# A change to a kernel

A Trainium2 kernel in raw Bass. Each change is traced through the code before it is run; then its result is given, and at the end why.

## The inputs

From the reference program:

~~~python
D_MODEL = 1024
BATCH = 1
SEQ = 256
DEPTH = 2
ATT_HEADS = 8
ATT_HEAD_DIM = 64
ATT_WIDTH = ATT_HEADS * ATT_HEAD_DIM
DILATED_PATTERNS = ((128, 1), (512, 4), (2048, 16))
ATT_BLOCK = 128
ROPE_THETA = 500000.0
ROPE_DIM = ATT_HEAD_DIM // 4
MLSTM_HEADS = 4
MLSTM_HEAD_DIM = 128
MLSTM_WIDTH = MLSTM_HEADS * MLSTM_HEAD_DIM
MLSTM_CHUNK = 64
CONV_WIDTH = 4
FORGET_BIAS = 3.0
D_FF = 4 * D_MODEL
NORM_EPS = 1e-6
COL_AQ = 0
COL_AK = COL_AQ + ATT_WIDTH
COL_AV = COL_AK + ATT_WIDTH
COL_MQ = COL_AV + ATT_WIDTH
COL_MK = COL_MQ + MLSTM_WIDTH
COL_MV = COL_MK + MLSTM_WIDTH
COL_MO = COL_MV + MLSTM_WIDTH
COL_MI = COL_MO + MLSTM_WIDTH
COL_MF = COL_MI + MLSTM_HEADS
COL_GA = COL_MF + MLSTM_HEADS
COL_GB = COL_GA + D_MODEL
D_IN = COL_GB + D_MODEL
N_BRANCH = 4
BRANCH_W = 256
GM_GROUPS = 4
GM_CHUNK = 128
GM_GD = BRANCH_W // GM_GROUPS
POOL_WINDOWS = (2, 4, 8, 16)
POOL_GD = BRANCH_W // len(POOL_WINDOWS)
ATT_HEADS_2 = 4
ATT_HD = BRANCH_W // ATT_HEADS_2
IDX_HD = 32
def setup_inputs(seed=0):
    out = dict(first_inputs(seed))
    for name, value in second_inputs(seed + 1).items():
        if name != "x":
            out[name + "_2"] = value
    return out
def setup_inputs(seed=0):
    import zlib
    import numpy as np
    out = dict(_drawn_inputs(seed))
    spreads = {}
    factors = {'gm_v_g_2': 3.214, 'conv_ln_b_2': 4.981, 'conv_b_2': 3.331, 'conv_ln_g_2': 2.841}
    for name, (base, spread) in spreads.items():
        noise = np.random.default_rng([zlib.crc32(name.encode()), seed]).standard_normal(out[name].shape)
        drawn = base * np.exp(spread * noise) if base else spread * noise
        out[name] = __import__('jax').numpy.asarray(drawn.astype(out[name].dtype))
    for name, factor in factors.items():
        out[name] = (out[name] * factor).astype(out[name].dtype)
    return out
~~~

## The kernel

This version passes the check below. Parts that the changes do not touch are left out, as marked.

~~~python
import math
from contextlib import ExitStack
import numpy as np
import concourse.bass as bass
from concourse import mybir
from concourse.alu_op_type import AluOpType as ALU
F32, F32R, I32 = mybir.dt.float32, mybir.dt.float32r, mybir.dt.int32
ACT = mybir.ActivationFunctionType
AX = mybir.AxisListType
P = 128
SEQ, DM, DEPTH = 256, 1024, 2
TT = SEQ // P
# ... lines 13 to 18 left out
MH, MD = 4, 128
RH = 8
# ... lines 21 to 23 left out
BW, BH, BD = 256, 4, 64
# ... lines 25 to 28 left out
FF_B = 11
# ... lines 30 to 36 stand in the diff
    def __init__(self, sem, per, start=0):
        self.sem, self.per, self.start = sem, per, start
    def at(self, layer, n):
        return layer * self.per + (self.start + n)
# ... lines 41 to 44 left out
        self.sem, self.per, self.n = sem, per, 0
# ... lines 46 to 48 left out
    def at(self, layer, later=0):
        return layer * self.per + (self.n - later)
# ... lines 51 to 62 left out
def last(ap, n):
    return ap.unsqueeze(len(ap.shape)).broadcast_to([*ap.shape, n])
# ... lines 65 to 82 left out
def split_high(k, act, st, layer, c, trips=0):
# ... lines 84 to 86 left out
    act.activation(k.w_hi[:, s, :], k.raw[:, s, :], ACT.Copy).then_inc(k.hi_ready, 1)
# ... lines 88 to 106 left out
def f_chunk(k, pe, c, banks, rows, act, pairs_ready=None):
# ... lines 108 to 110 left out
    for bank, kts in zip(banks, rows):
        for n in range(2):
            out = k.ps[:, bank, n * SEQ:(n + 1) * SEQ]
            for i, kt in enumerate(kts):
                if pairs_ready is not None and n == 0 and kt % 2 == 0:
                    pe.wait_ge(k.a_ready.sem, pairs_ready(kt // 2))
# ... lines 117 to 125 left out
    for tt in range(TT):
# ... lines 127 to 135 left out
    for tt in range(TT):
# ... lines 137 to 139 left out
def norm_rstd(k, dve, ch, layer, n):
    dve.wait_ge(k.ss_ready.sem, k.ss_ready.at(layer, TT * (n + 1)))
    dve.tensor_scalar(k.var[:, 0:TT], k.ss[:, 0:TT], 0.5 / DM, 0.5 * EPS, ALU.mult, ALU.add).then_inc(ch.sem, ch.one())
# ... lines 143 to 148 left out
def norm_scale(k, act, layer, n):
    act.wait_ge(k.scaled1.sem, k.scaled1.at(layer, 2 * n + 1))
    for h in range(2):
        cols = slice(h * DM // 2, (h + 1) * DM // 2)
        act.activation(k.xs[:, 0, cols], k.x[:, 0, cols], ACT.Copy, scale=k.rstd[:, 0:1]).then_inc(k.scaled0.sem, 1)
# ... lines 154 to 172 left out
def norm_low(k, dve, layer, n, gain):
    for b in range(4):
# ... lines 175 to 180 left out
        ins.then_inc(k.a_ready.sem, 1)
def residual(k, dve, st, layer, c, n):
    for tt in range(TT):
# ... lines 184 to 192 left out
def first_block(nc, k, d, sems):
    with ExitStack() as ctx:
        def sb(name, shape, dt=F32):
            return ctx.enter_context(nc.sbuf_tensor(name, shape, dt))
# ... lines 197 to 211 stand in the diff
        cos, sin = sb("cos", [P, TT, RH]), sb("sin", [P, TT, RH])
# ... lines 213 to 226 left out
        gates = sb("a_gates", [P, 16, SEQ])
# ... lines 228 to 233 left out
        ones = sb("ones", [P, SEQ])
# ... lines 235 to 244 left out
        yH = k.mixH[:, :].rearrange("p (f n) -> p f n", f=8)
# ... lines 246 to 252 stand in the diff
        k.nT_done, k.aH_ready, k.a_ready = sig("nT_done", 8), sig("aH_ready", 8), sig("a_ready", 8)
        rope_ready, angle_ready, trig_ready = sig("rope_ready", 1), sig("angle_ready", 0), sig("trig_ready", 0)
        half_ready = sig("half_ready", 1)
        t_evicted, f_evicted = sig("t_evicted", 4), sig("f_evicted", 14)
        qkT_done, qkF_ready = sig("qkT_done", 4), sig("qkF_ready", 4)
        conv_ready, convt_ready, mqk_ready = sig("conv_ready", 2), sig("convt_ready", 2), sig("mqk_ready", 2)
        gate_ready, gexp_ready, lf_ready = sig("gate_ready", 1), sig("gexp_ready", 2), sig("lf_ready", 1)
        sc_done, max_ready, exp_ready, p_ready = sig("sc_done", 2), sig("max_ready", 2), sig("exp_ready", 2), sig("p_ready", 2)
        gr_done, rows_ready, nm_done, epre_ready, et_ready = (
            sig("gr_done", 1), sig("rows_ready", 1), sig("nm_done", 1), sig("epre_ready", 1), sig("et_ready", 1))
# ... lines 263 to 268 left out
        relu_ready, sq_ready, hidH_ready, hid_ready = (
            sig("relu_ready", FF_A), sig("sq_ready", FF_A), sig("hidH_ready", FF_A), sig("hid_ready", FF_A))
        dve_chain = sig("dve_chain", DVE_A)
        fin = sig("fin", 0)
        block = ctx.enter_context(nc.Block())
# ... lines 274 to 277 left out
        def down_chunk(j):
# ... lines 279 to 289 stand in the diff
                pool.dma_start(rows[:, :], d.rows_a[l:l + 1, :].rearrange("a n -> (a n)").partition_broadcast(P))\
                    .then_inc(row_loaded.sem, 16)
                pool.wait_ge(k.a_ready.sem, k.a_ready.at(l - 1, 8))
                pool.dma_start(par[:, :], d.par_a[l * P:(l + 1) * P, :]).then_inc(par_loaded.sem, 16)
# ... lines 294 to 299 stand in the diff
                sp.dma_start(k.x[:, tt, :], d.x[tt * P:(tt + 1) * P, :]).then_inc(k.x_loaded, 16)
            for s in range(SLOTS):
                sp.dma_start(k.raw[:, s, :], d.w_a[s]).then_inc(k.raw_loaded[s], 16)
            with sp.Fori(1, DEPTH * CA // SLOTS) as g:
# ... lines 304 to 306 left out
            for s in range(SLOTS):
                sp.wait_ge(k.lo_ready, DEPTH * CA + s - SLOTS + 1)
                sp.dma_start(k.raw[:, s, :], d.w_b[s]).then_inc(k.raw_loaded[s], 16)
        @block.scalar
        def _(act):
            act.wait_ge(k.x_loaded, 16 * TT)
            act.wait_ge(angle_ready.sem, angle_ready.at(0, 1))
# ... lines 314 to 319 stand in the diff
                norm_scale(k, act, l, 0)
                act.wait_ge(par_loaded.sem, par_loaded.at(l, 16))
                norm_high(k, act, l, 0, par[:, PA_NORM:PA_MLP])
                act.wait_ge(half_ready.sem, half_ready.at(l, 1))
                high.upto(8)
                for b in range(4):
                    act.wait_ge(qkT_done.sem, qkT_done.at(l, b + 1))
                    act.activation(qkF[:, 2 * b:2 * b + 2, :].rearrange("p f n -> p (f n)"), k.ps[:, 4 + b, :],
                                   ACT.Copy).then_inc(qkF_ready.sem, 1)
# ... lines 329 to 357 left out
                def gate_in(i):
                    c = 13 + i
                    act.wait_ge(k.chunk_done, st.results(l, c))
                    for n in range(2):
                        f = 2 * i + n
                        out = mo[:, f, :] if i < 2 else gates[:, f - 4, :]
                        ins = act.activation(out, k.ps[:, i % 2, n * SEQ:(n + 1) * SEQ], ACT.Tanh,
                                             bias=par[:, PA_BMO + f:PA_BMO + f + 1], scale=0.5)
# ... lines 366 to 373 left out
                for s in range(TT):
# ... lines 375 to 380 stand in the diff
                for tt in range(TT):
                    ins = act.activation(hn[:, tt * 512:(tt + 1) * 512], k.ps[:, 2 + tt, :], ACT.Copy)
# ... lines 383 to 403 left out
                act.activation(yH[:, 4:8, :].rearrange("p f n -> p (f n)"), hn[:, :], ACT.Copy).then_inc(ybH_ready.sem, 1)
# ... lines 405 to 410 left out
                for i in range(4):
                    high.upto(26 + i)
                    act.wait_ge(mix_ready.sem, mix_ready.at(l, i + 1))
                    act.activation(k.aH[:, 2 * i:2 * i + 2, :].rearrange("p f n -> p (f n)"), mixed[:, i % 2, :],
                                   ACT.Copy, scale=0.5).then_inc(mixH_ready.sem, 1)
# ... lines 416 to 420 left out
                def unit(j, c_up, highs, trips=0, q=0):
# ... lines 422 to 428 left out
                    act.activation(hidH[:, j % 3, :], hid_r[:, j % 3, :], ACT.Copy).then_inc(hidH_ready.sem, 1)
# ... lines 430 to 439 left out
            norm_stats(k, act, DEPTH, 0)
        @block.vector
        def _(dve):
            ch = Chain(k.pre_chain, 0)
# ... lines 444 to 450 stand in the diff
            dve.wait_ge(ch.sem, ch.at(0))
# ... lines 452 to 457 left out
            c2 = float(np.float32(np.round((two_pi - c1) * 2 ** 21) / 2 ** 21))
            c3 = float(np.float32(two_pi - c1 - c2))
# ... lines 460 to 463 left out
            pi = float(np.nextafter(np.float32(math.pi), np.float32(0)))
# ... lines 465 to 470 left out
# ... lines 471 to 476 stand in the diff
                ch = Chain(dve_chain.sem, DVE_A)
                def bias_rows(n, width=512):
                    return rows[:, n * 512:n * 512 + width]
                norm_rstd(k, dve, ch, l, 0)
                dve.wait_ge(par_loaded.sem, par_loaded.at(l, 16))
                dve.memset(z_pad[:, :, 0:CONV - 1], 0.0).then_inc(ch.sem, ch.one())
                dve.tensor_scalar(par[:, PA_BMO:PA_CW], par[:, PA_BMO:PA_CW], 0.5, None, ALU.mult).then_inc(half_ready.sem, 1)
                norm_low(k, dve, l, 0, par[:, PA_NORM:PA_MLP])
                dve.wait_ge(row_loaded.sem, row_loaded.at(l, 16))
# ... lines 486 to 563 left out
                def patterns(qt):
# ... lines 565 to 570 stand in the diff
                dve.wait_ge(gr_done.sem, gr_done.at(l, 1))
                b_row, a_row, negM, m_row = (g_rows[:, i, :] for i in range(4))
                one4 = ones[0:MH, :]
# ... lines 574 to 622 left out
                dve.tensor_tensor(hn_v, hn_v, last(y_, MD), ALU.mult).then_inc(hn_ready.sem, 1)
# ... lines 624 to 699 left out
            dve.wait_ge(k.ss_ready.sem, k.ss_ready.at(DEPTH, TT))
            ch = Chain(fin.sem, 0)
            dve.tensor_scalar(k.var[:, 0:TT], k.ss[:, 0:TT], 0.5 / DM, 0.5 * EPS, ALU.mult, ALU.add).then_inc(ch.sem, ch.one())
            dve.wait_ge(ch.sem, ch.at(0))
            rsqrt(dve, ch, 0, k.rstd[:, 0:TT], k.var[:, 0:TT], k.tmp[:, 0:TT])
            dve.wait_ge(row_loaded.sem, row_loaded.at(DEPTH, 16))
            for tt in range(TT):
                dve.scalar_tensor_tensor(k.x[:, tt, :], k.x[:, tt, :], k.rstd[:, tt:tt + 1], rows[:, 0:DM],
# ... lines 708 to 710 left out
        def _(pe):
            aop = lambda kt: (k.aH[:, kt, :], k.aL[:, kt, :])
# ... lines 713 to 718 stand in the diff
                    for half in range(2):
                        c = 2 * n + half
                        pe.wait_ge(k.lo_ready, st.count(l, c))
                        if n == 0:
                            pe.wait_ge(k.a_ready.sem, k.a_ready.at(l, 2 * half + 2))
# ... lines 724 to 878 left out
                for j in range(13, 16):
# ... lines 880 to 886 stand in the diff
OUT_OF_REACH = -3e38
TAKEN = float(np.float32(-3.3e38))
DVE_B = 201
POOL_B = 63
def second_block(nc, k, d, sems):
    with ExitStack() as ctx:
        def sb(name, shape, dt=F32):
            return ctx.enter_context(nc.sbuf_tensor(name, shape, dt))
# ... lines 895 to 911 stand in the diff
        uv = GU[:, 0:TT * 2 * BW].rearrange("p (t n) -> p t n", t=TT)
        vn = GU[:, TT * 2 * BW:].rearrange("p (t n) -> p t n", t=TT)
        pT = GU[:, :].rearrange("p (h b n) -> p h b n", h=BH, b=3)
        hid_r = GU[:, 0:2 * 512].rearrange("p (s n) -> p s n", s=2)
        y0 = sb("y0", [P, TT, BW])
        xc = y0
        qkF = sb("b_qkF", [P, 4, SEQ])
        v_tok = sb("b_v_tok", [P, TT, BH, BD + 1])
# ... lines 920 to 922 left out
        logit = rel
# ... lines 924 to 929 stand in the diff
        yb2 = sb("yb2", [P, TT, BW])
# ... lines 931 to 941 left out
        cstat = sb("cstat", [P, 4, TT])
# ... lines 943 to 945 left out
        yL = k.mixL[:, :].rearrange("p (f n) -> p f n", f=8)
# ... lines 947 to 964 stand in the diff
            sig(n, p) for n, p in (("gelu_ready", 2), ("vss_ready", 2), ("vn_ready", 1), ("gm_done", 1), ("y0_ready", 1),
                                   ("y0T_done", 1), ("y0H_ready", 1), ("y0_split", 1)))
        wi_done, wi_ready, rel_done, rel_ready = (sig(n, 1) for n in ("wi_done", "wi_ready", "rel_done", "rel_ready"))
        f_evicted, hc_ready, conv_done, pool_ready, taps_ready, conv_rest = (
            sig("f_evicted", 22), sig("hc_ready", 1), sig("conv_done", 1), sig("pool_ready", 1),
            sig("taps_ready", 1), sig("conv_rest", 1))
        ct_done, xc_ready, css_ready, cdiag_ready, lnT_done, ln_ready, lt_ready, y3_ready, y3H_ready, y3_split = (
            sig(n, 2 if n == "css_ready" else 1) for n in (
                "ct_done", "xc_ready", "css_ready", "cdiag_ready", "lnT_done", "ln_ready", "lt_ready", "y3_ready",
# ... lines 974 to 992 left out
        def down_chunk(f, j):
# ... lines 994 to 1008 stand in the diff
                for qt in range(TT):
                    n = (qt + 1) * P
                    lo = 0 if qt == 0 else P
                    skew = bass.AP(tensor=d.bias_line.tensor, offset=h * 2 * SEQ + SEQ - 1 - qt * P,
                                   ap=[[BH * 2 * SEQ - 1, P], [1, n]])
                    pool.dma_start(bias[:, 2 * e + j, lo:lo + n], skew).then_inc(bias_moved.sem, 16)
# ... lines 1015 to 1019 left out
# ... lines 1020 to 1026 stand in the diff
                pool.wait_ge(taps_ready.sem, taps_ready.at(l, 1))
                pool.wait_ge(post_ready.sem, post_ready.at(l, 1))
                pool.tensor_tensor(k.x[:, 0, :], k.x[:, 0, :], k.xs[:, 0, :], ALU.add).then_inc(k.x_new.sem, 1)
# ... lines 1030 to 1042 stand in the diff
                                                     ALU.mult, ALU.add).then_inc(ch.sem, ch.one())
# ... lines 1044 to 1088 left out
                pool.dma_start(gain_row[:, :], d.post_gains[l * 3 + 2].partition_broadcast(P)).then_inc(row_loaded.sem, 16)
                pool.wait_ge(k.a_ready.sem, k.a_ready.at(l, 12))
                pool.dma_start(par[:, :], d.par_b[bass.ds((l + 1) * P, P), :]).then_inc(par_loaded.sem, 16)
                pool.dma_start(v_gain[:, :], d.v_gain[l + 1].partition_broadcast(P)).then_inc(par_loaded.sem, 16)
# ... lines 1093 to 1095 left out
                pool.dma_start(gain_row[:, :], d.post_gains[l * 3 + 3].partition_broadcast(P)).then_inc(row_loaded.sem, 16)
                assert ch.n == POOL_B, ("pool", ch.n)
            pool.wait_ge(par_loaded.sem, par_loaded.at(DEPTH, 32))
            pool.wait_ge(row_loaded.sem, row_loaded.at(DEPTH, 16))
        @block.sync
        def _(sp):
            with sp.Fori(1, DEPTH * CB // SLOTS) as g:
                for s in range(SLOTS):
                    sp.wait_ge(k.lo_ready, g * SLOTS + (DEPTH * CA + s - SLOTS + 1))
                    sp.dma_start(k.raw[:, s, :], d.w_b[g * SLOTS + s]).then_inc(k.raw_loaded[s], 16)
            for s in range(AHEAD):
                sp.wait_ge(k.lo_ready, DEPTH * (CA + CB) + s - SLOTS + 1)
                sp.dma_start(k.raw[:, s, :], d.w_b[s]).then_inc(k.raw_loaded[s], 16)
            sp.wait_ge(k.x_new.sem, k.x_new.at(DEPTH, 2))
            for tt in range(TT):
                sp.dma_start(d.out[tt * P:(tt + 1) * P, :], k.x[:, tt, :]).then_inc(k.stored, 16)
# ... lines 1112 to 1122 stand in the diff
                    if j >= 2:
# ... lines 1124 to 1128 left out
                    act.activation(hidH[:, j % 2, :], hid_r[:, j % 2, :], ACT.Copy).then_inc(hidH_ready.sem, 1)
# ... lines 1130 to 1146 left out
            with act.Fori(0, DEPTH) as l:
# ... lines 1148 to 1150 left out
                act.wait_ge(par_loaded.sem, par_loaded.at(l, 32))
# ... lines 1152 to 1174 left out
                act.activation(flat(conv_y[:, :, :]), k.ps[:, 0, :], ACT.Tanh, scale=0.5).then_inc(f_evicted.sem, 1)
# ... lines 1176 to 1181 left out
                act.activation(flat(idxF[:, :, :]), k.ps[:, 0, :], ACT.Copy).then_inc(f_evicted.sem, 1)
                act.wait_ge(y0T_done.sem, y0T_done.at(l, 1))
                act.activation(flat(yH[:, 0:2, :]), k.ps[:, 3, :], ACT.Copy).then_inc(y0H_ready.sem, 1)
                high.upto(M0 + 9)
                for i in range(2):
                    act.wait_ge(k.chunk_done, st.results(l, M0 + 7 + i))
                    act.activation(flat(qkF[:, 2 * i:2 * i + 2, :]), k.ps[:, 1 - i, :], ACT.Copy).then_inc(f_evicted.sem, 1)
                    if i == 0:
                        act.wait_ge(rel_done.sem, rel_done.at(l, 1))
                        for h in range(IH):
# ... lines 1192 to 1198 stand in the diff
                       .then_inc(f_evicted.sem, 1)
                    high.upto(G0 + i + 3)
                def soft(qt):
                    act.wait_ge(max_ready.sem, max_ready.at(l, 2 - qt))
                    n, lo = (P, 0) if qt == 0 else (2 * P, P)
                    for h in range(BH):
# ... lines 1205 to 1223 left out
                act.activation(flat(yH[:, 4:6, :]), k.ps[:, 3, :], ACT.Copy).then_inc(y2H_ready.sem, 1)
# ... lines 1225 to 1231 left out
                act.wait_ge(lnT_done.sem, lnT_done.at(l, 1))
# ... lines 1233 to 1237 left out
                act.activation(flat(xc[:, :, :]), flat(conv_y[:, :, :]), ACT.Tanh, scale=0.5).then_inc(lt_ready.sem, 1)
                gate_in(13)
                act.wait_ge(y3_ready.sem, y3_ready.at(l, 1))
                act.activation(flat(yH[:, 6:8, :]), flat(conv_y[:, :, :]), ACT.Copy, scale=0.5).then_inc(y3H_ready.sem, 1)
# ... lines 1242 to 1250 left out
                for i in range(4):
                    high.upto(BR + 3 + i)
                    act.wait_ge(mix_ready.sem, mix_ready.at(l, i + 1))
                    act.activation(flat(k.aH[:, 2 * i:2 * i + 2, :]), gated[i % 2][0], ACT.Copy, scale=0.5)\
# ... lines 1255 to 1259 left out
                norm_high(k, act, l, 2, par[:, PB_N2:PB_DW])
                high.upto(F0[1] + 2)
                mlp(l, high, 1)
                split_ahead(split_high, k, act, st, l + 1)
# ... lines 1264 to 1271 stand in the diff
                    n = (l * 2 + f) * FF_B + q + (j + 1)
# ... lines 1273 to 1292 left out
            def post(l, ch, n, half):
                for tt in range(TT):
# ... lines 1295 to 1301 left out
                    if tt == 0:
                        dve.wait_ge(row_loaded.sem, row_loaded.at(l, 16 * (n + 1)))
# ... lines 1304 to 1313 left out
            with dve.Fori(0, DEPTH) as l:
# ... lines 1315 to 1317 left out
                dve.wait_ge(par_loaded.sem, par_loaded.at(l, 32))
# ... lines 1319 to 1325 left out
                dve.tensor_tensor(ws, ws, mid(tri, 4), ALU.mult).then_inc(ch.sem, ch.one())
# ... lines 1327 to 1329 left out
                dve.tensor_scalar(vstat[:, 1, :], vstat[:, 0, :], 0.5 / BW, 0.5 * EPS, ALU.mult, ALU.add).then_inc(ch.sem, ch.one())
# ... lines 1331 to 1397 left out
                    dve.scalar_tensor_tensor(out, src, BD ** -0.5, b, ALU.mult, ALU.add).then_inc(l_ready.sem, 1)
# ... lines 1399 to 1410 stand in the diff
                    if r == 1:
# ... lines 1412 to 1426 left out
                for qt, cols in ((1, slice(P, 3 * P)), (0, slice(0, P))):
                    v = logit[:, :, cols]
                    dve.tensor_tensor(v, v, mid(keep[:, cols], BH), ALU.add).then_inc(ch.sem, ch.one())
# ... lines 1430 to 1455 left out
                dve.tensor_reduce(cstat[:, 0, :], byt, AX.X, ALU.add).then_inc(ch.sem, ch.one())
                dve.wait_ge(ch.sem, ch.at(l))
                dve.tensor_scalar(cstat[:, 0, :], cstat[:, 0, :], -1.0 / BW, None, ALU.mult).then_inc(ch.sem, ch.one())
                dve.wait_ge(ch.sem, ch.at(l))
                for tt in range(TT):
                    ins = dve.tensor_scalar(xc[:, tt, :], byt[:, tt, :], cstat[:, 0, tt:tt + 1], None, ALU.add)
# ... lines 1462 to 1466 left out
                dve.tensor_scalar(cstat[:, 1, :], cstat[:, 1, :], 0.5 / BW, 0.5 * EPS, ALU.mult, ALU.add).then_inc(ch.sem, ch.one())
# ... lines 1468 to 1474 stand in the diff
                low.upto(M0 + 22)
                dve.wait_ge(lt_ready.sem, lt_ready.at(l, 1))
                dve.scalar_tensor_tensor(flat(conv_y[:, :, :]), flat(xc[:, :, :]), 1.0, flat(conv_y[:, :, :]), ALU.add, ALU.mult)\
# ... lines 1478 to 1480 left out
                dve.scalar_tensor_tensor(flat(yL[:, 6:8, :]), flat(conv_y[:, :, :]), 0.5, flat(yH[:, 6:8, :]).bitcast(F32),
# ... lines 1482 to 1513 left out
                norm_low(k, dve, l, 2, par[:, PB_N2:PB_DW])
# ... lines 1515 to 1520 left out
        def _(pe):
# ... lines 1522 to 1532 stand in the diff
                    pe.wait_ge(k.lo_ready, st.count(l, a_chunk(f, j), trips))
                    if j >= 2:
                        pe.wait_ge(silu_ready.sem, base + (j - 1))
                    f_chunk(k, pe, a_chunk(f, j), [2 * (j % 2)], [range(8)], aop,
                            (lambda i: k.a_ready.at(l, 8 * f + i + 1)) if j == 0 else None)
# ... lines 1538 to 1541 left out
                def down(j, trips=0, q=0):
# ... lines 1543 to 1545 left out
                    t_chunk(k, pe, down_chunk(f, j), range(2), DM, hid, t_out, j == 0, j == FF_B - 1,
# ... lines 1547 to 1553 left out
                        down(j, q * 2, q * 2)
# ... lines 1555 to 1561 stand in the diff
                norm_transpose(k, pe, l, 1)
                for half in range(2):
                    pe.wait_ge(k.lo_ready, st.count(l, M0 + half))
                    pe.wait_ge(k.a_ready.sem, k.a_ready.at(l, 4 + 2 * half + 2))
# ... lines 1566 to 1568 left out
                t_chunk(k, pe, M0 + 2, range(8), 256, aop, lambda tt, h: k.ps[:, 0, tt * BW:(tt + 1) * BW], True, True)
                pe.wait_ge(par_loaded.sem, par_loaded.at(l, 32))
# ... lines 1571 to 1594 left out
                def to_features(bank, src, by=None):
                    for f in range(2):
                        for tt in range(TT):
                            out, a = k.ps[:, bank, f * SEQ + tt * P:f * SEQ + (tt + 1) * P], src[:, tt, f * P:(f + 1) * P]
                            if by is None:
                                ins = pe.transpose(out, a, k.ident)
                            else:
                                ins = pe.matmul(out, a, by[:, tt, :], start=True, stop=True)
                    return ins
                pe.wait_ge(y0_ready.sem, y0_ready.at(l, 1))
                to_features(3, y0).then_inc(y0T_done.sem, 1)
# ... lines 1606 to 1650 left out
                to_features(3, yb2).then_inc(y2T_done.sem, 1)
                feature(19)
                pe.wait_ge(conv_done.sem, conv_done.at(l, 1))
                for tt in range(TT):
                    for f in range(2):
                        ins = pe.transpose(k.ps[:, 6, tt * BW + f * P:tt * BW + (f + 1) * P], conv_y[:, f, tt * P:(tt + 1) * P], k.ident)
                ins.then_inc(ct_done.sem, 1)
# ... lines 1658 to 1666 stand in the diff
                    j, e = g // 2, g % 2
# ... lines 1668 to 1694 left out
def tensors(nc, k, ctx):
    def sb(name, shape, dt=F32):
        return ctx.enter_context(nc.sbuf_tensor(name, shape, dt))
    k.ps = ctx.enter_context(nc.psum_tensor("ps", [P, 8, 512], F32))
    k.raw = sb("raw", [P, SLOTS, CH])
    k.w_hi, k.w_lo = sb("w_hi", [P, SLOTS, CH], F32R), sb("w_lo", [P, SLOTS, CH], F32R)
# ... lines 1701 to 1710 stand in the diff
def constants_a():
    c = np.zeros((P, KA_END), np.float32)
    t, s = np.arange(SEQ)[:, None], np.arange(SEQ)[None, :]
    dist = t - s
# ... lines 1715 to 1728 stand in the diff
def t_pack(w, width):
# ... lines 1730 to 1733 left out
def pack_first(a, l):
# ... lines 1735 to 1749 left out
    par = columns(a["norm_mix_w"][l], a["norm_mlp_w"][l], b[1536:2560], b[3072:3584], b[3592:5640],
                  a["conv_w"][l].reshape(-1), a["conv_b"][l], a["mlstm_norm_w"][l])
    rows = np.concatenate([b[0:1536], b[2560:3072], b[3584:3592]])
    return chunks, par, rows
def constants_b():
    c = np.zeros((P, KB_END), np.float32)
    c[:, KB_ID:KB_ADD] = np.eye(P)
    dist = np.arange(SEQ)[:, None] - np.arange(SEQ)[None, :]
    reach = np.where(dist >= 0, 0.0, OUT_OF_REACH).astype(np.float32)
    c[:, KB_ADD:KB_ADD + P], c[:, KB_ADD + P:KB_CNT] = reach[:P, :P], reach[P:]
    count = c[:, KB_CNT:KB_TRI].reshape(P, 2, SEQ)
# ... lines 1761 to 1772 stand in the diff
    for j in range(FF_B):
        chunks += a[j + 1:j + 2] + b[j + 1:j + 2] + dn[j:j + 1]
    return chunks
def pack_second(a, l):
# ... lines 1777 to 1788 left out
    par = np.concatenate([
# ... lines 1790 to 1795 left out
def pack(inputs):
# ... lines 1797 to 1799 left out
    gains = [a[n][l] for l in range(DEPTH) for n in ("ffn1_post_g_2", "mix_post_g_2", "ffn2_post_g_2")]
    arrays = {
        "x": a["x"][0],
        "positions": a["positions"].reshape(TT, P).T,
        "w_a": np.stack([c for chunks, _, _ in first for c in chunks]),
        "par_a": np.concatenate([par for _, par, _ in first]),
        "rows_a": np.stack([rows for _, _, rows in first]),
        "final_norm_w": a["final_norm_w"],
        "consts_a": constants_a(),
        "w_b": np.stack([c for chunks, _ in second for c in chunks]),
# ... lines 1810 to 1815 stand in the diff
    return {n: np.ascontiguousarray(v) for n, v in arrays.items()}
def program(nc, d):
    k = Names()
    with ExitStack() as ctx:
        tensors(nc, k, ctx)
        first_block(nc, k, d, ctx)
        second_block(nc, k, d, ctx)
def kernel(**inputs):
# ... lines 1824 to 1830 left out
    d.bias_line = nc.dram_tensor("bias_line", (P, BH, 2 * SEQ), F32, kind="Internal").ap()
# ... lines 1832 to 1835 left out
~~~

## The check

Each version is built for the chip and then run in the instruction-level simulator with its race detector on. The run must end, and the outputs must be finite and agree with the reference within bounds. A version can fail by a data race, a semaphore race, a deadlock, NaN or inf, wrong values, a read of memory that it has not written, or a refusal by the build. The simulator fills memory that was never written with NaN and refuses most reads of bytes that still belong to an earlier tile. The race detector takes semaphore waits and drains, with what follows from them, as order. Queue order serves between TensorE's matmuls and transposes, except in the row-tile case below; on another engine it does not order a compute instruction's write after an earlier compute instruction's read, whatever the distance. It also counts as data races, when nothing orders them, two engines on one PSUM bank and 32-partition quadrant, reads included; two matmuls from different row tiles of one tiling mode into one bank and quadrant; and two Pool instructions in which different Q7 cores both read or both write the same 16 partitions, the cores being counted from each operand's start partition. A wait on an engine's compute instruction covers its earlier compute instructions. Most reads of SBUF or PSUM bytes last written under another tensor's name are refused, padding included.

## Change 1, to the kernel above

~~~diff
--- before.py
+++ after.py
@@ -30,7 +30,8 @@
 NBR = 4
 PA_NORM, PA_MLP, PA_BQK, PA_BMO, PA_BG, PA_CW, PA_CB, PA_MN, PA_END = np.cumsum([0, 8, 8, 8, 4, 16, 32, 8, 4])
 ROWS_A = 4 * 512 + 8
-KA_ID, KA_ADD, KA_MULT, KA_CAUS, KA_SEL, KA_FREQ, KA_END = np.cumsum([0, P, 3 * P, 3 * P, 3 * P, MH * P, RH])
+KA_ID, KA_FREQ, KA_ADD, KA_MULT, KA_CAUS, KA_SEL, KA_END = np.cumsum([0, P, RH, 3 * P, 3 * P, 3 * P, MH * P])
+KB_ID, KB_ADD, KB_CNT, KB_TRI, KB_END = np.cumsum([0, P, 3 * P, 2 * SEQ, P])
 AHEAD = 2
 DVE_A = 112
 class Signal:
@@ -197,15 +198,15 @@
         def sig(name, per, start=0):
             return Signal(sems.enter_context(nc.semaphore("a_" + name)), per, start)
         st = Stream(0, CA)
-        consts = sb("a_consts", [P, int(KA_END)])
-        k.ident = consts[:, KA_ID:KA_ADD]
+        consts = k.consts
+        k.ident = consts[:, KA_ID:KA_FREQ]
         att_add = consts[:, KA_ADD:KA_MULT]
         att_mult = consts[:, KA_MULT:KA_CAUS]
         ml_add = consts[:, KA_CAUS:KA_SEL]
-        sel = consts[0:MH, KA_SEL:KA_FREQ].rearrange("p (h n) -> p h n", h=MH)
-        freq = consts[:, KA_FREQ:KA_END]
+        sel = consts[0:MH, KA_SEL:KA_END].rearrange("p (h n) -> p h n", h=MH)
+        freq = consts[:, KA_FREQ:KA_ADD]
         par = sb("a_par", [P, int(PA_END)])
-        rows = sb("a_rows", [P, ROWS_A])
+        rows = k.rows
         pos_i = sb("pos_i", [P, TT], I32)
         pos_f = sb("pos_f", [P, TT])
         angle = sb("angle", [P, 4, TT, RH])
@@ -246,7 +247,14 @@
         yL = k.mixL[:, :].rearrange("p (f n) -> p f n", f=8)
         hidH = k.mixH[:, 0:3 * 512].rearrange("p (s n) -> p s n", s=3)
         hidL = k.mixL[:, 0:3 * 512].rearrange("p (s n) -> p s n", s=3)
-        const_loaded, par_loaded, row_loaded = sig("const_loaded", 0), sig("par_loaded", 16), sig("row_loaded", 16)
+        head_loaded, const_loaded, hot_loaded = sig("head_loaded", 0), sig("const_loaded", 0), sig("hot_loaded", 0)
+        par_loaded, row_loaded = sig("par_loaded", 16), sig("row_loaded", 16)
+        rel_rep_ready, line_done, line_ready = sig("rel_rep_ready", 0), sig("line_done", 0), sig("line_ready", 0)
+        wide = lambda v: v.rearrange("p f n -> p (f n)")
+        hot = wide(gates[0:32, 0:2, :])
+        rel_rep = wide(gates[0:32, 2:4, :]).rearrange("p (h n) -> p h n", h=BH)
+        rel_sb = gates[0:32, 4, 0:BH]
+        line = gates[:, 8:16, :].rearrange("p (h a) n -> p h (a n)", h=BH)
         k.x_new, k.ss_ready, k.tile_done = sig("x_new", 4), sig("ss_ready", 4), sig("tile_done", 2)
         k.scaled0, k.scaled1 = sig("scaled0", 4), sig("scaled1", 4)
         k.xs = R1[:, 0:TT * DM].rearrange("p (t n) -> p t n", t=TT)
@@ -279,11 +287,16 @@
             return FFC + (3 + 2 * j if j < FF_A - 2 else 2 * FF_A - 2 + j - (FF_A - 2))
         @block.gpsimd
         def _(pool):
-            pool.dma_start(consts[:, :], d.consts_a).then_inc(const_loaded.sem, 16)
-            pool.dma_start(pos_i[:, :], d.positions).then_inc(const_loaded.sem, 16)
+            pool.dma_start(pos_i[:, :], d.positions).then_inc(head_loaded.sem, 16)
+            pool.dma_start(consts[:, 0:KA_ADD], d.consts_a[:, 0:KA_ADD]).then_inc(head_loaded.sem, 16)
+            pool.dma_start(par[:, :], d.par_a[0:P, :]).then_inc(par_loaded.sem, 16)
             pool.dma_start(rows[:, :], d.rows_a[0:1, :].rearrange("a n -> (a n)").partition_broadcast(P))\
                 .then_inc(row_loaded.sem, 16)
-            pool.dma_start(par[:, :], d.par_a[0:P, :]).then_inc(par_loaded.sem, 16)
+            pool.dma_start(hot, d.hot_b).then_inc(hot_loaded.sem, 16)
+            pool.dma_start(rel_sb, d.rel_bias).then_inc(hot_loaded.sem, 16)
+            pool.dma_start(consts[:, KA_ADD:KA_END], d.consts_a[:, KA_ADD:KA_END]).then_inc(const_loaded.sem, 16)
+            pool.wait_ge(line_ready.sem, 1)
+            pool.dma_start(d.bias_line, line).then_inc(k.bias_moved, 16)
             for l in range(1, DEPTH):
                 pool.wait_ge(t_evicted.sem, t_evicted.at(l - 1, 4))
                 pool.wait_ge(gate_ready.sem, gate_ready.at(l - 1, 1))
@@ -294,6 +307,9 @@
             pool.wait_ge(t_evicted.sem, t_evicted.at(DEPTH - 1, 4))
             pool.wait_ge(gate_ready.sem, gate_ready.at(DEPTH - 1, 1))
             pool.dma_start(rows[:, 0:DM], d.final_norm_w.partition_broadcast(P)).then_inc(row_loaded.sem, 16)
+            pool.dma_start(k.par_b, d.par_b[0:P, :]).then_inc(k.par_b_loaded, 16)
+            pool.wait_ge(k.a_ready.sem, k.a_ready.at(DEPTH - 1, 8))
+            pool.dma_start(consts[:, KB_ADD:KB_END], d.consts_b[:, KB_ADD:KB_END]).then_inc(k.consts_b_loaded, 16)
         @block.sync
         def _(sp):
             for tt in range(TT):
@@ -314,6 +330,10 @@
             act.activation(sin[:, :, :], angle[:, 0], ACT.Sin).then_inc(trig_ready.sem, 1)
             act.activation(cos[:, :, :], angle[:, 1], ACT.Sin).then_inc(trig_ready.sem, 1)
             split_ahead(split_high, k, act, st, 0)
+            act.wait_ge(line_done.sem, line_done.at(0, 1))
+            for h in range(BH):
+                ins = act.activation(line[:, h, :], k.ps[:, h, :], ACT.Copy)
+            ins.then_inc(line_ready.sem, 1)
             with act.Fori(0, DEPTH) as l:
                 high = Splitter(split_high, k, act, st, l, AHEAD)
                 norm_stats(k, act, l, 0)
@@ -375,6 +395,7 @@
                     for h in range(MH):
                         act.activation(ml_w[s][:, h, :], ml_w[s][:, h, :], ACT.Exp, bias=ml_cols[:, 0, s, h:h + 1])
                 act.activation(exp_m[:, :, :], ml_cols[:, 1], ACT.Exp, scale=-1.0).then_inc(et_ready.sem, 1)
+                act.wait_ge(k.bias_moved, 16)
                 gate_in(2)
                 gate_in(3)
                 act.wait_ge(num_done.sem, num_done.at(l, 1))
@@ -444,7 +465,7 @@
             dve.memset(ones[:, :], 1.0).then_inc(k.pre_chain, 1)
             ch.n = 1
             dve.memset(v_tok[:, :, :, AD:AD + 1], 1.0).then_inc(ch.sem, ch.one())
-            dve.wait_ge(const_loaded.sem, const_loaded.at(0, 32))
+            dve.wait_ge(head_loaded.sem, head_loaded.at(0, 32))
             dve.tensor_copy(pos_f[:, :], pos_i[:, :]).then_inc(ch.sem, ch.one())
             dve.wait_ge(ch.sem, ch.at(0))
             dve.tensor_tensor(angle[:, 0], last(pos_f[:, :], RH), mid(freq, TT), ALU.mult).then_inc(ch.sem, ch.one())
@@ -471,6 +492,8 @@
             dve.tensor_scalar(angle[:, 0:2], angle[:, 0:2], pi, -pi, ALU.min, ALU.max).then_inc(angle_ready.sem, 1)
             dve.wait_ge(k.x_loaded, 16 * TT)
             dve.sem_inc(k.x_new.sem, TT)
+            dve.wait_ge(hot_loaded.sem, hot_loaded.at(0, 32))
+            dve.tensor_copy(rel_rep, last(rel_sb, P)).then_inc(rel_rep_ready.sem, 1)
             split_ahead(split_low, k, dve, st, 0)
             with dve.Fori(0, DEPTH) as l:
                 low = Splitter(split_low, k, dve, st, l, AHEAD)
@@ -565,6 +588,7 @@
                     dve.wait_ge(exp_ready.sem, exp_ready.at(l, 2 - qt))
                     lo, n = (0, P) if qt == 0 else (P, 2 * P)
                     dve.tensor_tensor(logit[qt], logit[qt], mid(att_mult[:, lo:lo + n], AH), ALU.mult).then_inc(p_ready.sem, 1)
+                dve.wait_ge(const_loaded.sem, const_loaded.at(0, 16))
                 masked_max(1)
                 masked_max(0)
                 low.upto(15)
@@ -713,6 +737,11 @@
             yop = lambda kt: (yH[:, kt, :], yL[:, kt, :])
             pe.wait_ge(k.x_loaded, 16 * TT)
             pe.sem_inc(k.chunk_done, SLOTS)
+            pe.wait_ge(rel_rep_ready.sem, rel_rep_ready.at(0, 1))
+            for h in range(BH):
+                ins = pe.matmul(k.ps[:, h, :], rel_rep[:, h, :], hot, start=True, stop=True)
+            ins.then_inc(line_done.sem, 1)
+            pe.wait_ge(line_ready.sem, line_ready.at(0, 1))
             with pe.Fori(0, DEPTH) as l:
                 norm_transpose(k, pe, l, 0)
                 for n in range(4):
@@ -880,7 +909,6 @@
                     down(j, down_chunk(j))
 (PB_N1, PB_NM, PB_N2, PB_DW, PB_CB, PB_LG, PB_LB, PB_PS, PB_GB, PB_WI, PB_WS, PB_PW, PB_VG, PB_END) = np.cumsum(
     [0, 8, 8, 8, 2 * TAPS, 2, 2, 2, 2, 4, 8 * IH, 4 * P, 2 * 64, 0])
-KB_ID, KB_ADD, KB_CNT, KB_TRI, KB_HOT, KB_END = np.cumsum([0, P, 3 * P, 2 * SEQ, P, 2 * SEQ])
 POOL_PAD = 16
 CONV_PAD = TAPS - 1
 POOL_TAPS = 16
@@ -895,17 +923,17 @@
         def sig(name, per, start=0):
             return Signal(sems.enter_context(nc.semaphore("b_" + name)), per, start)
         st = Stream(DEPTH * CA, CB)
-        consts = sb("b_consts", [P, int(KB_HOT)])
+        consts = k.consts
         k.ident = consts[:, KB_ID:KB_ADD]
         reach = consts[:, KB_ADD:KB_CNT]
         inv_count = consts[:, KB_CNT:KB_TRI].rearrange("p (f n) -> p f n", f=2)
-        tri = consts[:, KB_TRI:KB_HOT]
-        par = sb("b_par", [P, int(PB_END)])
+        tri = consts[:, KB_TRI:KB_END]
+        par = k.par_b
         wi = par[:, PB_WI:PB_WS].rearrange("p (k n) -> p k n", k=KT)
         ws = par[:, PB_WS:PB_PW].rearrange("p (g n) -> p g n", g=4)
         pw = par[:, PB_PW:PB_VG].rearrange("p (j n) -> p j n", j=2)
-        v_gain = sb("v_gain", [P, BW])
-        gain_row = sb("gain_row", [P, DM])
+        v_gain = consts[:, KB_END:KB_END + BW]
+        gain_row = k.rows[:, 0:DM]
         bias = sb("bias", [P, BH, 3 * P])
         gates = sb("b_gates", [P, NBR * 8, SEQ])
         GU = sb("GU", [P, TT * 3 * BW])
@@ -924,6 +952,7 @@
         score = sb("score", [P, 3 * P])
         keep = sb("keep", [P, 3 * P])
         top8 = sb("top8", [P, TT, 8])
+        diag = consts[:, KB_END + BW:KB_END + BW + TT * P].rearrange("p (t n) -> p t n", t=TT)
         w_idx = sb("w_idx", [P, TT, IH])
         rmax = sb("b_rmax", [P, TT, BH])
         rsum = sb("b_rsum", [P, TT, BH])
@@ -947,18 +976,13 @@
         hidH = k.mixH[:, 0:2 * 512].rearrange("p (s n) -> p s n", s=2)
         hidL = k.mixL[:, 0:2 * 512].rearrange("p (s n) -> p s n", s=2)
         flat = lambda v: v.rearrange("p f n -> p (f n)")
-        hot = flat(gates[0:32, 0:2, :])
-        rel_rep = flat(gates[0:32, 2:4, :]).rearrange("p (h n) -> p h n", h=BH)
-        rel_sb = gates[0:32, 4, 0:BH]
-        line = gates[:, 8:16, :].rearrange("p (h a) n -> p h (a n)", h=BH)
-        const_loaded, par_loaded, row_loaded, bias_moved = (
-            sig("const_loaded", 48), sig("par_loaded", 32), sig("row_loaded", 48), sig("bias_moved", 0))
+        const_loaded, par_loaded = Signal(k.consts_b_loaded, 16), Signal(k.par_b_loaded, 32)
+        row_loaded, bias_moved = sig("row_loaded", 48), Signal(k.bias_moved, 0)
         k.x_new, k.ss_ready, k.tile_done = sig("x_new", 6), sig("ss_ready", 6), sig("tile_done", 3)
         k.scaled0, k.scaled1 = sig("scaled0", 6), sig("scaled1", 6)
         k.xs = gates[:, 16:24, :].rearrange("p (t a) n -> p t (a n)", t=TT)
         k.nT_done, k.aH_ready, k.a_ready = sig("nT_done", 12), sig("aH_ready", 12), sig("a_ready", 12)
         pss_ready, post_ready = sig("pss_ready", 6), sig("post_ready", 3)
-        rel_rep_ready, line_done, line_ready = sig("rel_rep_ready", 0), sig("line_done", 0), sig("line_ready", 0)
         silu_ready, gated_ready, hidH_ready, hid_ready = (
             sig(n, 2 * FF_B) for n in ("silu_ready", "gated_ready", "hidH_ready", "hid_ready"))
         gelu_ready, vss_ready, vn_ready, gm_done, y0_ready, y0T_done, y0H_ready, y0_split = (
@@ -994,15 +1018,8 @@
             return F0[f] + (3 * j + 4 if j < FF_B - 1 else 3 * FF_B - 1)
         @block.gpsimd
         def _(pool):
-            pool.dma_start(hot, d.consts_b[0:32, KB_HOT:KB_END]).then_inc(const_loaded.sem, 16)
-            pool.dma_start(rel_sb, d.rel_bias).then_inc(const_loaded.sem, 16)
-            pool.dma_start(consts[:, :], d.consts_b[:, 0:KB_HOT]).then_inc(const_loaded.sem, 16)
-            pool.dma_start(par[:, :], d.par_b[0:P, :]).then_inc(par_loaded.sem, 16)
             pool.dma_start(v_gain[:, :], d.v_gain[0].partition_broadcast(P)).then_inc(par_loaded.sem, 16)
             pool.dma_start(gain_row[:, :], d.post_gains[0].partition_broadcast(P)).then_inc(row_loaded.sem, 16)
-            pool.wait_ge(const_loaded.sem, const_loaded.at(0, 48))
-            pool.wait_ge(line_ready.sem, line_ready.at(0, 1))
-            pool.dma_start(d.bias_line, line).then_inc(bias_moved.sem, 16)
             pool.wait_ge(bias_moved.sem, bias_moved.at(0, 16))
             for h in range(BH):
                 j, e = head_slot(h)
@@ -1020,7 +1037,7 @@
             with pool.Fori(0, DEPTH) as l:
                 ch = Chain(pool_chain.sem, POOL_B)
                 value = held(pool, par_loaded.at(l, 32))
-                pool.wait_ge(const_loaded.sem, 48)
+                pool.wait_ge(const_loaded.sem, 16)
                 pool.wait_ge(par_loaded.sem, value)
                 taps = par[:, PB_DW:PB_CB]
                 pool.tensor_scalar(taps, taps, 0.5, None, ALU.mult).then_inc(taps_ready.sem, 1)
@@ -1030,13 +1047,13 @@
                 pool.wait_ge(k.x_new.sem, k.x_new.at(l, 4))
                 pool.dma_start(gain_row[:, :], d.post_gains[l * 3 + 1].partition_broadcast(P)).then_inc(row_loaded.sem, 16)
                 value = held(pool, hc_ready.at(l, 1))
-                pool.wait_ge(const_loaded.sem, 48)
+                pool.wait_ge(const_loaded.sem, 16)
                 pool.wait_ge(hc_ready.sem, value)
                 def weigh(t):
                     for f in range(2):
                         w = par[:, PB_DW + 2 * t + f:PB_DW + 2 * t + f + 1]
                         value = held(pool, ch.at(l, f))
-                        pool.wait_ge(const_loaded.sem, 48)
+                        pool.wait_ge(const_loaded.sem, 16)
                         pool.wait_ge(ch.sem, value)
                         if t == 0:
                             pool.tensor_scalar(conv_p[:, f, :], conv_x[:, f, 0:SEQ], w, par[:, PB_CB + f:PB_CB + f + 1],
@@ -1112,11 +1129,6 @@
             sp.wait_ge(k.stored, 16 * TT)
         @block.scalar
         def _(act):
-            act.wait_ge(const_loaded.sem, const_loaded.at(0, 48))
-            act.wait_ge(line_done.sem, line_done.at(0, 1))
-            for h in range(BH):
-                ins = act.activation(line[:, h, :], k.ps[:, h, :], ACT.Copy)
-            ins.then_inc(line_ready.sem, 1)
             def mlp(l, high, f):
                 def unit(j, highs, trips=0, q=0):
                     act.wait_ge(k.chunk_done, st.results(l, a_chunk(f, j), trips))
@@ -1192,7 +1204,6 @@
                             ins = act.activation(rel[:, h, :], k.ps[:, 4 + h, 0:3 * P], ACT.Relu, scale=ID ** -0.5)
                         ins.then_inc(rel_ready.sem, 1)
                     high.upto(M0 + 10 + i)
-                act.wait_ge(bias_moved.sem, bias_moved.at(0, 16 * (1 + 2 * BH)))
                 def gate_in(i):
                     act.wait_ge(k.chunk_done, st.results(l, G0 + i))
                     act.activation(flat(gates[:, 2 * i:2 * i + 2, :]), k.ps[:, (i + 1) % 2, :], ACT.Tanh, scale=0.5)\
@@ -1264,8 +1275,7 @@
                 post_stats(l, 2, CB - 1)
         @block.vector
         def _(dve):
-            dve.wait_ge(const_loaded.sem, const_loaded.at(0, 48))
-            dve.tensor_copy(rel_rep, last(rel_sb, P)).then_inc(rel_rep_ready.sem, 1)
+            dve.wait_ge(const_loaded.sem, 16)
             dve.memset(v_tok[:, :, :, BD:BD + 1], 1.0).then_inc(k.x_new.sem, TT)
             def mlp(l, low, f):
                 def unit(j, lows, trips=0, q=0):
@@ -1399,12 +1409,12 @@
                 dve.wait_ge(bias_moved.sem, bias_moved.at(0, 16 * (1 + 2 * BH)))
                 for r in range(TOPK // 8):
                     value = held(dve, ch.at(l))
-                    dve.wait_ge(const_loaded.sem, 48)
+                    dve.wait_ge(const_loaded.sem, 16)
                     dve.wait_ge(ch.sem, value)
                     for qt, cols in tiles:
                         dve.max(top8[:, qt, :], score[:, cols]).then_inc(ch.sem, ch.one())
                     value = held(dve, ch.at(l))
-                    dve.wait_ge(const_loaded.sem, 48)
+                    dve.wait_ge(const_loaded.sem, 16)
                     dve.wait_ge(ch.sem, value)
                     for qt, cols in tiles:
                         dve.match_replace(score[:, cols], top8[:, qt, :], score[:, cols], TAKEN).then_inc(ch.sem, ch.one())
@@ -1468,7 +1478,7 @@
                 dve.wait_ge(ch.sem, ch.at(l))
                 rsqrt(dve, ch, l, cstat[:, 2, :], cstat[:, 1, :], cstat[:, 3, :])
                 for tt in range(TT):
-                    ins = dve.tensor_scalar(k.diag[:, tt, :], k.ident, cstat[:, 2, tt:tt + 1], None, ALU.mult)
+                    ins = dve.tensor_scalar(diag[:, tt, :], k.ident, cstat[:, 2, tt:tt + 1], None, ALU.mult)
                     if tt == 0:
                         ins.then_inc(ch.sem, ch.one())
                 ins.then_inc(cdiag_ready.sem, 1)
@@ -1522,11 +1532,7 @@
             aop = lambda kt: (k.aH[:, kt, :], k.aL[:, kt, :])
             yop = lambda kt: (yH[:, kt, :], yL[:, kt, :])
             t_out = lambda tt, h: k.ps[:, 4 + 2 * tt + h, :]
-            pe.wait_ge(rel_rep_ready.sem, rel_rep_ready.at(0, 1))
-            pe.wait_ge(const_loaded.sem, const_loaded.at(0, 48))
-            for h in range(BH):
-                ins = pe.matmul(k.ps[:, h, :], rel_rep[:, h, :], hot, start=True, stop=True)
-            ins.then_inc(line_done.sem, 1)
+            pe.wait_ge(const_loaded.sem, 16)
             def mlp(l, f):
                 def up(j, trips=0, q=0):
                     base = (l * 2 + f) * FF_B + q
@@ -1555,7 +1561,6 @@
                 up(10)
                 down(9)
                 down(10)
-            pe.wait_ge(line_ready.sem, line_ready.at(0, 1))
             with pe.Fori(0, DEPTH) as l:
                 norm_transpose(k, pe, l, 0)
                 mlp(l, 0)
@@ -1658,9 +1663,9 @@
                 feature(20)
                 feature(21)
                 pe.wait_ge(cdiag_ready.sem, cdiag_ready.at(l, 1))
-                to_features(7, xc, k.diag).then_inc(lnT_done.sem, 1)
+                to_features(7, xc, diag).then_inc(lnT_done.sem, 1)
                 feature(22)
-                pe.wait_ge(const_loaded.sem, const_loaded.at(0, 48))
+                pe.wait_ge(const_loaded.sem, 16)
                 pe.wait_ge(pool_ready.sem, pool_ready.at(l, 1))
                 pe.wait_ge(y2_split.sem, y2_split.at(l, 1))
                 for g in range(4):
@@ -1701,10 +1706,14 @@
     k.x = sb("x", [P, TT, DM])
     k.aH, k.aL = sb("aH", [P, KT, SEQ], F32R), sb("aL", [P, KT, SEQ], F32R)
     k.mixH, k.mixL = sb("mixH", [P, 8 * SEQ], F32R), sb("mixL", [P, 8 * SEQ], F32R)
-    k.diag = sb("diag", [P, TT, P])
+    k.consts = sb("consts", [P, int(max(KA_END, KB_END))])
+    k.rows = sb("rows", [P, ROWS_A])
+    k.par_b = k.rows[:, ROWS_A - int(PB_END):ROWS_A]
     k.ss, k.var, k.rstd, k.tmp = (sb(n, [P, 8]) for n in ("ss", "var", "rstd", "tmp"))
     k.x_loaded = ctx.enter_context(nc.semaphore("x_loaded"))
     k.pre_chain = ctx.enter_context(nc.semaphore("pre_chain"))
+    k.consts_b_loaded, k.par_b_loaded, k.bias_moved = (
+        ctx.enter_context(nc.semaphore(n)) for n in ("consts_b_loaded", "par_b_loaded", "bias_moved"))
     k.raw_loaded = [ctx.enter_context(nc.semaphore(f"raw_loaded{s}")) for s in range(SLOTS)]
     k.hi_ready, k.lo_ready, k.chunk_done, k.stored = (
         ctx.enter_context(nc.semaphore(n)) for n in ("hi_ready", "lo_ready", "chunk_done", "stored"))
@@ -1715,14 +1724,14 @@
     mult = sum(((dist >= 0) & (dist % r == 0) & (dist // r <= w // r)).astype(np.float32)
                for w, r in ((128, 1), (512, 4), (2048, 16)))
     add = np.where(mult > 0, 0.0, NEG).astype(np.float32)
-    c[:, KA_ID:KA_ADD] = np.eye(P)
+    c[:, KA_ID:KA_FREQ] = np.eye(P)
     for lo, m in ((KA_ADD, add), (KA_MULT, mult)):
         c[:, lo:lo + P], c[:, lo + P:lo + 3 * P] = m[:P, :P], m[P:]
     causal = np.where(dist >= 0, 0.0, NEG).astype(np.float32).T
     c[:, KA_CAUS:KA_CAUS + SEQ], c[:, KA_CAUS + SEQ:KA_SEL] = causal[:P], causal[P:, P:]
     for h in range(MH):
         c[h, KA_SEL + h * P:KA_SEL + (h + 1) * P] = 1.0
-    c[:, KA_FREQ:KA_END] = (np.float64(500000.0) ** (-np.arange(0, 2 * RH, 2) / (2 * RH))).astype(np.float32)
+    c[:, KA_FREQ:KA_ADD] = (np.float64(500000.0) ** (-np.arange(0, 2 * RH, 2) / (2 * RH))).astype(np.float32)
     return c
 def f_pack(w):
     return [w[:, i:i + 256].reshape(8, P, 256).transpose(1, 0, 2).reshape(P, CH) for i in range(0, w.shape[1], 256)]
@@ -1761,12 +1770,15 @@
     for g, w in enumerate((2, 4, 8, 16)):
         count[64 * (g % 2):64 * (g % 2) + 64, g // 2] = 1.0 / np.minimum(np.arange(1, SEQ + 1), w)
     c[:, KB_CNT:KB_TRI] = count.reshape(P, -1)
-    c[:, KB_TRI:KB_HOT] = np.triu(np.ones((P, P)))
+    c[:, KB_TRI:KB_END] = np.triu(np.ones((P, P)))
+    return c
+def hot_distances():
     n = np.arange(SEQ)
     large = 16 + (np.log(np.maximum(n, 1) / 16) / math.log(8) * 16).astype(np.int64)
     bucket = np.where(n < 16, n, np.minimum(large, 31))
-    c[bucket[::-1], KB_HOT + np.arange(SEQ)] = 1.0
-    return c
+    hot = np.zeros((32, 2 * SEQ), np.float32)
+    hot[bucket[::-1], np.arange(SEQ)] = 1.0
+    return hot
 def mlp_pack(gu, down):
     a, b, dn = f_pack(gu[:, :256 * FF_B]), f_pack(gu[:, 256 * FF_B:]), t_pack(down, DM)
     chunks = [a[0], b[0]]
@@ -1810,6 +1822,7 @@
         "par_b": np.concatenate([par for _, par in second + second[-1:]]),
         "v_gain": np.stack([a["gm_v_g_2"][l] for l in (*range(DEPTH), DEPTH - 1)]),
         "post_gains": np.stack(gains + gains[-1:]),
+        "hot_b": hot_distances(),
         "rel_bias": a["rel_bias_2"],
         "consts_b": constants_b(),
     }
~~~

### Trace

1. The diff, in order.
- Column tables: `KA_FREQ` moves to directly after `KA_ID`; the KB table moves up and loses `KB_HOT`.
- First block names: `consts` becomes `k.consts`, `rows` becomes `k.rows`.
- First block signals and views: adds `head_loaded`, `hot_loaded` and the rel/line signals, with `hot`, `rel_rep`, `rel_sb` and `line` as views of `a_gates`.
- First block Pool: loads split by use, bias line store moved here, `par_b` and `consts_b` prefetched at the end.
- First block ACT, DVE, PE: bias line computed in banks 0 to 3; ACT waits for `bias_moved`; DVE waits for `const_loaded` before `masked_max(1)`.
- Second block: `consts`, `par`, `v_gain`, `gain_row` and `diag` become parts of the shared tensors; signals wrap shared semaphores; constant waits go from 48 to 16; bias line code goes.
- `tensors` and packing: `k.diag` goes, three semaphores are added, and `hot_b` becomes its own array.

2. Column arithmetic. KA: ID 0, FREQ 128, ADD 136, MULT 520, CAUS 904, SEL 1288, END 1800. KB: ID 0, ADD 128, CNT 512, TRI 1024, END 1152. `k.consts` has max(1800, 1152) = 1800 columns. `v_gain` is 1152 to 1408 and `diag` 1408 to 1664, inside the tensor and disjoint from the `consts_b` load (128 to 1152). The rewritten fills use matching boundaries: `c[:, KA_ID:KA_FREQ] = np.eye(P)`, frequencies in `KA_FREQ:KA_ADD`, `sel` up to `KA_END`. Indices agree.

3. `k.rows` has 4*512 + 8 = 2056 columns. `par_b` is its last `PB_END` columns and `gain_row` the first 1024. `PB_END` holds `TAPS` and `IH`, whose values are left out; its printed remainder is 24 + 8 + 4 + 512 + 128 = 676. Overlap needs `PB_END` above 1032, so 2*TAPS + 8*IH above 356. `logit = rel`, sliced and masked with `mid(keep[:, cols], BH)`, suggests `IH` = 4, leaving `TAPS` above 162 for an overlap. That is not plausible for the conv, though its value is unseen.

4. Is the identity present in the second block, which loads only from `KB_ADD`? Columns 0 to 128 came from `consts[:, 0:KA_ADD]` under the same tensor name, and both tables put `np.eye(P)` there. DVE waits `head_loaded` 32, the sum of two 16-count DMAs, then increments `rel_rep_ready`. PE waits on that before its first use of `k.ident`. This closes, and `freq` is behind the same DVE wait.

5. Are the late constants read too early? `att_mult` appears in text above the new `const_loaded` wait, but at body indentation of `def patterns(qt)`, whereas the wait stands at loop level before `masked_max(1)`. The definition executes nothing. In the printed code `att_add`, `att_mult` and `ml_add` serve masking on DVE, after the wait. `sel` sits on `g_rows`-like rows on PE; DVE makes those after `gr_done`, later still in its queue. The lines of that PE read are left out; on the printed order the signal from DVE carries the DMA's arrival.

6. Bias line producer chain. Pool loads `hot` and `rel_sb` (hot_loaded 32). DVE waits 32, copies `rel_rep` and increments. PE waits 1 and issues four matmuls: K=32, M=128, N=512, one full 2 KiB bank each, the Trainium skill's PSUM page limit. Each has `start=True`. ACT waits `line_done`, copies banks 0 to 3, increments `line_ready`; PE waits `line_ready` before the layer loop writes banks again. No two engines share a bank unordered. `line` is gates 8 to 15, 8*256 = 2048 words = 4*512, matching `bias_line` (128, 4, 512).

7. Can this prologue deadlock? PE posts `SLOTS` into `chunk_done` before it waits on `rel_rep_ready`. DVE posts that before its `split_ahead`, so it needs only DMA arrivals. ACT does its `split_ahead` before `line_done`; what that needs (raw weights, `chunk_done`) does not depend on the line. Pool issues every load before waiting on `line_ready`. No cycle. The layer-1 Pool waits follow the bias store, so `bias_moved` reaches 16 without depending on layer progress past `gate_in(2)`.

8. Overwriting the staging. `gate_in(i)` writes gates 2i-4 and 2i-3 for i at least 2: i=2 gates 0, 1; i=4 gates 4, 5; i=6 gates 8, 9. `hot` and `rel_rep` were last read by PE before `line_done`, which ACT awaited; `rel_sb` was read by DVE before `rel_rep_ready`, hence also before. `line` is read by DMA, and `act.wait_ge(k.bias_moved, 16)` stands before `gate_in(2)`. On trip two the value is still 16, harmlessly met. Hidden aliases of `gates` in the left-out declarations cannot be checked.

9. The `bias_moved` count. One store gives 16. The second block adds BH*TT = 8 DMAs, 128 more, and DVE waits 16*(1+8) = 144, the full total. Pool waits 16 before the DRAM reads start. The Trainium skill's DMA page says only the full count means the data landed, with different DMAs on one semaphore able to fill a partial count; neither wait is partial at its time. The removed ACT wait at 144 guarded gates against the line DMA; that DMA now reads `a_gates` and ACT's wait of step 8 covers it. The DVE reader of `bias` keeps its own wait at 144.

10. Prefetch of `par_b` over rows. For the last layer Pool first waits `t_evicted` at 4 and `gate_ready` at 1, the conditions for overwriting all of `rows` between layers: four 512-wide evictions and the 8 gate columns. `final_norm_w` takes columns 0 to 1024, disjoint from `par_b` by step 3.

11. Prefetch of `consts_b` over 128 to 1152 waits `a_ready.at(DEPTH - 1, 8)` = 16. The second four `norm_low` increments of layer 1 come after the mixer. DVE's own mask reads precede them in time, since the normed value depends on the attention and mLSTM results. PE's `sel` lies at 1288 and above, untouched. The MLP phase and final norm read only identity and `rows`.

12. Parameter counts: `par_b_loaded` gets 16 from the first block and 16 from `v_gain`, so `at(0, 32)` = 32; layer 1 is 64, and the final wait is 96. All are full totals. `consts_b_loaded` gets one DMA and every wait is 16. ACT's removed constant wait has no printed ACT read of `consts` to protect.

13. Across the blocks, `gain_row` is written over `final_norm_w`, and `v_gain` over `ml_add` and `sel` columns, with no printed wait in Pool. Does anything order these with the first block's last DVE read? Those reads precede the end of one `nc.Block()`, and the second block opens after the first's `ExitStack` closes, freeing its memory for reuse under new names. If block exit synchronises the engines, both accesses are ordered; its lowering is not printed, so this is a residual risk. For `sel`, PE work completed well before the final DVE instruction. Names stay `rows` and `consts`, so no foreign-name read arises.

14. `diag` is written by DVE and read by PE after `cdiag_ready`, as SBUF F32 at 4-byte offsets: legal. The 2D load of `hot_b` is (32, 512) on both sides.

15. Space: second block changes by 1800 + 2056 - 1152 - 256 - 1024 - 256 - `PB_END` = 1168 - `PB_END` words; with `PB_END` at 676 or more that is at most 492 words, under 2 KiB. The first block shrinks by 256 words. The total cannot be formed.

16. Weighing: no printed line yields a fault. The riskiest new access is ACT's overwrite of `line` in `gate_in` while its DMA may be reading, closed by `act.wait_ge(k.bias_moved, 16)`. Remaining risks are the space total, hidden `gates` aliases and block-exit ordering. The version is expected to pass.

Verdict before the run: it passes the check (chance of passing: 83 in 100).

### Result

The version passed the check.

## Why change 1 passed

A near version failed with a data race:

~~~text
RaceCondition: Single-core race (core 0)
WRITE(a_gates) without proper synchronization with prior op READ(a_gates) that updates bias_moved to 16, but this WRITE only waited on bias_moved >= 0. The prior op is SDMA packets on SWDGE queue 0 (qPoolDynamic) engines 0,1,2,3,4,5,6,7,8,9,10,11,12,13,14,15 (#7 on engine 0).
Prior Instruction I-60 :  PL DMACopy wait:S[a_line_ready]>=1 out=[dt.float32@bias_line_set:[[2048, 128], [1, 2048]]] in=[dt.float32@a_gates_set+2048:[[4096, 128], [1, 2048]]] queue=qPoolDynamic mode=Copy oob_is_err=True cce_op=AluOpType.bypass single_packet=False ant_dge_precooked=False  update:S[bias_moved]+=16
[cut]
~~~

From that version to this one:

~~~diff
--- before.py
+++ after.py
@@ -396,4 +396,5 @@
                         act.activation(ml_w[s][:, h, :], ml_w[s][:, h, :], ACT.Exp, bias=ml_cols[:, 0, s, h:h + 1])
                 act.activation(exp_m[:, :, :], ml_cols[:, 1], ACT.Exp, scale=-1.0).then_inc(et_ready.sem, 1)
+                act.wait_ge(k.bias_moved, 16)
                 gate_in(2)
                 gate_in(3)
~~~

The bias line is now built in the first block, in `line = gates[:, 8:16, :]`, and Pool stores it with `pool.dma_start(d.bias_line, line).then_inc(k.bias_moved, 16)`. That DMA may still be reading SBUF when ACT, on its own queue, has moved on. The first printed writer of those bytes in the layer loop is `gate_in`, which puts tanh results into `gates[:, f - 4, :]`: i = 6 reaches slots 8 and 9. In the passing version `act.wait_ge(k.bias_moved, 16)` stands before `gate_in(2)`, so the write waits until the DMA has completed. Only one DMA has incremented the semaphore by then, so 16 is its full count.

The near version lacks that one line. Its message names the pair's first half, I-60, reading `a_gates_set+2048`, which is slot 8 at 256 columns a slot, updating `bias_moved` to 16, and a WRITE of `a_gates` that "only waited on bias_moved >= 0". The writer's instruction is cut off. One wait on ACT's queue removes the fault, so the write is ACT's or ordered behind ACT's, and `gate_in` is the printed writer that fits.

The deciding rule is the checker's, seen in the message: a write must be ordered after the earlier read, here by a wait on the semaphore which that read's DMA updates. The Trainium skill's DMA page agrees that only the full 16 means the transfer is done.

The trace in hindsight. Step 8 decided it: it found the DMA's read of `line`, the overwrite at i = 6 and the closing wait. Step 5 is weak in placing the `sel` read by a guess, and it overstates the print: of the three masks it names, only `att_mult` has a printed read, while `att_add` and `ml_add` have only their definitions; step 3 rested on `TAPS` and `IH`, not printed; hidden aliases of `gates` in step 8, block exit in step 13 and the space total in step 15 were also left open. The pass settles these for the simulator; on the chip they are not run.

To carry over. When a buffer that a DMA reads is moved into a region that an engine later overwrites, check that the overwriting engine is ordered after that DMA's completion before its first write there, for example by a wait, its own or through another engine's signal, for that DMA's full semaphore count.
